# RWKV chunk scan: the triangular inverse is folded into the key rows and the R0 term before the per-chunk recurrence

A Trainium2 kernel in Tile, reviewed for correctness before it was run.

## The reference

~~~python
import math
import jax, jax.numpy as jnp
from jax import lax
import numpy as np
D_MODEL = 1024
BATCH = 1
SEQ = 1024
DEPTH = 1
DEC_BATCH = 8
DEC_SEQ = 4
PAST_LEN = 256
PAGE_SIZE = 128
R_HEADS = 8
R_HD = 64
R_WIDTH = R_HEADS * R_HD
LORA_W = 64
LORA_A = 64
SHIFT_COLS = 3 * R_WIDTH + LORA_W + LORA_A
GN_EPS = 64e-5
A_GROUPS = ((128, 1), (512, 4), (2048, 16))
N_GROUPS = 3
A_HEADS = 4
A_HD = 128
A_QKV_W = N_GROUPS * A_HEADS * A_HD
A_WIDTH = A_HEADS * A_HD
N_IN = SHIFT_COLS + R_WIDTH + 3 * A_QKV_W + A_WIDTH + 2 * D_MODEL
ALPHA = (2 * DEPTH) ** 0.25
BETA = (8 * DEPTH) ** -0.25
LN_EPS = 1e-5
NEG = -1e30
kernel_name = "rwkv7_dilated_attn_hybrid_step"
F32 = jnp.float32
def _split(t, sizes):
    return jnp.split(t, [int(s) for s in np.cumsum(sizes)[:-1]], axis=-1)
def layer_norm(x, g, b):
    xf = x.astype(F32)
    mu = jnp.mean(xf, -1, keepdims=True)
    var = jnp.mean(jnp.square(xf - mu), -1, keepdims=True)
    return ((xf - mu) * lax.rsqrt(var + LN_EPS) * g.astype(F32) + b.astype(F32)).astype(x.dtype)
def rwkv_mix(zs, z_gate, wkv0, w0, w_w2, a0, w_a2, k_k, k_a, r_k, lnx_g, lnx_b):
    B, T, _ = zs.shape
    r, k, v, wd, ad = _split(zs.astype(F32), [R_WIDTH, R_WIDTH, R_WIDTH, LORA_W, LORA_A])
    w = -jax.nn.softplus(-(w0.astype(F32) + jnp.tanh(wd) @ w_w2.astype(F32))) - 0.5
    decay = jnp.exp(-jnp.exp(w))
    a = jax.nn.sigmoid(a0.astype(F32) + ad @ w_a2.astype(F32))
    kk = (k * k_k.astype(F32)).reshape(B, T, R_HEADS, R_HD)
    kk = kk / jnp.maximum(jnp.linalg.norm(kk, axis=-1, keepdims=True), 1e-12)
    k = k * (1.0 + (a - 1.0) * k_a.astype(F32))
    hs = lambda t: t.reshape(B, T, R_HEADS, R_HD)
    r, decay, k, v, a = hs(r), hs(decay), hs(k), hs(v), hs(a)
    xs = tuple(jnp.moveaxis(t, 1, 0) for t in (r, decay, k, v, kk, a))
    def step(S, inp):
        r_t, w_t, k_t, v_t, kk_t, a_t = inp
        sa = jnp.einsum('bhvk,bhk->bhv', S, -kk_t)
        S = (S * w_t[:, :, None, :] + sa[..., None] * (kk_t * a_t)[:, :, None, :]
             + v_t[..., None] * k_t[:, :, None, :])
        return S, jnp.einsum('bhvk,bhk->bhv', S, r_t)
    S_fin, o = lax.scan(step, wkv0.astype(F32), xs)
    o = jnp.moveaxis(o, 0, 1)
    mu = jnp.mean(o, -1, keepdims=True)
    var = jnp.mean(jnp.square(o - mu), -1, keepdims=True)
    o = ((o - mu) * lax.rsqrt(var + GN_EPS)).reshape(B, T, R_WIDTH) * lnx_g.astype(F32) + lnx_b.astype(F32)
    bonus = (jnp.sum(r * k * r_k.astype(F32), -1, keepdims=True) * v).reshape(B, T, R_WIDTH)
    y = (o + bonus) * jax.nn.silu(z_gate.astype(F32))
    return y.astype(zs.dtype), S_fin.astype(wkv0.dtype)
def dilated_attn_prompt(q, k, v, d, span):
    B, S, H, E = q.shape
    L = -(-S // d)
    nb = -(-L // span)
    Lp = nb * span
    pad = Lp * d - S
    def to_blocks(t):
        t = jnp.pad(t, ((0, 0), (0, pad), (0, 0), (0, 0)))
        t = jnp.swapaxes(t.reshape(B, Lp, d, H, E), 1, 2)
        return t.reshape(B, d, nb, span, H, E)
    def with_prev(t):
        prev = jnp.pad(t[:, :, :-1], ((0, 0), (0, 0), (1, 0), (0, 0), (0, 0), (0, 0)))
        return jnp.concatenate([prev, t], axis=3)
    qb = to_blocks(q)
    kc, vc = with_prev(to_blocks(k)), with_prev(to_blocks(v))
    s = jnp.einsum('bdnqhe,bdnkhe->bdnhqk', qb, kc).astype(F32) * (1.0 / math.sqrt(E))
    i = jnp.arange(span)[:, None]
    j = jnp.arange(2 * span)[None, :]
    dist = span + i - j
    valid = (dist >= 0) & (dist <= span)
    first = (jnp.arange(nb)[:, None, None] == 0) & (j[None] < span)
    valid = valid[None] & ~first
    s = jnp.where(valid[None, None, :, None], s, NEG)
    m = jnp.max(s, -1, keepdims=True)
    p = jnp.exp(s - m)
    l = jnp.sum(p, -1)
    o = jnp.einsum('bdnhqk,bdnkhe->bdnqhe', p, vc.astype(F32))
    o = o / jnp.swapaxes(l, 3, 4)[..., None]
    lse = jnp.swapaxes(m[..., 0] + jnp.log(l), 3, 4)
    def from_blocks(t):
        rest = t.shape[4:]
        t = jnp.swapaxes(t.reshape((B, d, Lp) + rest), 1, 2)
        return t.reshape((B, Lp * d) + rest)[:, :S]
    return from_blocks(o), from_blocks(lse)
def dilated_attn_cached(q, k, v, buf, d, span):
    B, T, H, E = q.shape
    Wb = buf.shape[1]
    kall = jnp.concatenate([buf[:, :, 0].astype(k.dtype), k], axis=1)
    vall = jnp.concatenate([buf[:, :, 1].astype(v.dtype), v], axis=1)
    idx = Wb + jnp.arange(T)[:, None] - jnp.arange(span + 1)[None, :] * d
    valid = idx >= 0
    idxc = jnp.maximum(idx, 0)
    kg = jnp.take(kall, idxc, axis=1)
    vg = jnp.take(vall, idxc, axis=1)
    s = jnp.einsum('bthe,btjhe->bthj', q, kg).astype(F32) * (1.0 / math.sqrt(E))
    s = jnp.where(valid[None, :, None, :], s, NEG)
    m = jnp.max(s, -1, keepdims=True)
    p = jnp.exp(s - m)
    l = jnp.sum(p, -1)
    o = jnp.einsum('bthj,btjhe->bthe', p, vg.astype(F32)) / l[..., None]
    return o, m[..., 0] + jnp.log(l)
def layer(x, shift_prev, wkv0, kv_bufs, w_in, b_gate, mu_shift, w0, w_w2, a0, w_a2, k_k, k_a, r_k,
          lnx_g, lnx_b, w_oa, w_ob, w_out, ln_g, ln_b):
    B, T, _ = x.shape
    h = x @ w_in
    zs, z_r, q, k, v, z_a, g_r, g_a = _split(
        h, [SHIFT_COLS, R_WIDTH, A_QKV_W, A_QKV_W, A_QKV_W, A_WIDTH, D_MODEL, D_MODEL])
    prev = jnp.concatenate([shift_prev[:, None].astype(zs.dtype), zs[:, :-1]], axis=1)
    zs_mixed = zs + mu_shift * (prev - zs)
    y_r, wkv_new = rwkv_mix(zs_mixed, z_r, wkv0, w0, w_w2, a0, w_a2, k_k, k_a, r_k, lnx_g, lnx_b)
    q = q.reshape(B, T, N_GROUPS, A_HEADS, A_HD)
    k = k.reshape(B, T, N_GROUPS, A_HEADS, A_HD)
    v = v.reshape(B, T, N_GROUPS, A_HEADS, A_HD)
    outs, lses, new_kv = [], [], []
    for g, (win, dil) in enumerate(A_GROUPS):
        span = win // dil
        qg, kg, vg = q[:, :, g], k[:, :, g], v[:, :, g]
        if kv_bufs is None:
            o, lse = dilated_attn_prompt(qg, kg, vg, dil, span)
            keep = min(win, T)
            new_kv.append(jnp.stack([kg[:, T - keep:], vg[:, T - keep:]], axis=2))
        else:
            o, lse = dilated_attn_cached(qg, kg, vg, kv_bufs[g], dil, span)
            new_kv.append(jnp.stack([kg, vg], axis=2))
        outs.append(o)
        lses.append(lse)
    wts = jax.nn.softmax(jnp.stack(lses, 0), axis=0)
    o = jnp.einsum('gbth,gbthe->bthe', wts, jnp.stack(outs, 0))
    y_a = (o.reshape(B, T, A_WIDTH) * jax.nn.silu(z_a.astype(F32))).astype(x.dtype)
    gate_r = jax.nn.sigmoid(g_r + b_gate[:D_MODEL])
    gate_a = jax.nn.sigmoid(g_a + b_gate[D_MODEL:])
    mix = gate_r * (y_r @ w_oa) + gate_a * (y_a @ w_ob)
    y = layer_norm(ALPHA * x + mix @ w_out, ln_g, ln_b)
    return y, new_kv, wkv_new, zs[:, -1]
def setup_inputs(seed: int = 0) -> dict:
    key = jax.random.key(seed)
    ks = jax.random.split(key, 32)
    n = lambda i, shape: jax.random.normal(ks[i], shape, F32)
    L = DEPTH
    col_scale = np.ones((N_IN,), np.float32)
    col_scale[2 * R_WIDTH:3 * R_WIDTH] = BETA
    v0 = SHIFT_COLS + R_WIDTH + 2 * A_QKV_W
    col_scale[v0:v0 + A_QKV_W] = BETA
    wb = [min(w, PAST_LEN) for (w, _) in A_GROUPS]
    return {
        "x_prompt": n(0, (BATCH, SEQ, D_MODEL)),
        "x_sample": n(1, (DEC_BATCH, DEC_SEQ, D_MODEL)),
        "cache_kv_g1": n(2, (L, DEC_BATCH, wb[0], 2, A_HEADS, A_HD)),
        "cache_kv_g2": n(3, (L, DEC_BATCH, wb[1], 2, A_HEADS, A_HD)),
        "cache_kv_g3": n(4, (L, DEC_BATCH, wb[2], 2, A_HEADS, A_HD)),
        "state_rwkv_wkv": 0.5 * n(5, (L, DEC_BATCH, R_HEADS, R_HD, R_HD)),
        "state_rwkv_shift": n(6, (L, DEC_BATCH, SHIFT_COLS)),
        "w_in": n(7, (L, D_MODEL, N_IN)) * (D_MODEL ** -0.5) * jnp.asarray(col_scale),
        "b_gate": 0.1 * n(8, (L, 2 * D_MODEL)),
        "mu_shift": jax.random.uniform(ks[9], (L, SHIFT_COLS), F32),
        "w0": jax.random.uniform(ks[10], (L, R_WIDTH), F32, -3.0, 1.0),
        "w_w2": n(11, (L, LORA_W, R_WIDTH)) * (LORA_W ** -0.5),
        "a0": 0.5 * n(12, (L, R_WIDTH)),
        "w_a2": n(13, (L, LORA_A, R_WIDTH)) * (LORA_A ** -0.5),
        "k_k": 0.85 + 0.05 * n(14, (L, R_WIDTH)),
        "k_a": 1.0 + 0.05 * n(15, (L, R_WIDTH)),
        "r_k": 0.1 * n(16, (L, R_HEADS, R_HD)),
        "lnx_g": 1.0 + 0.05 * n(17, (L, R_WIDTH)),
        "lnx_b": 0.02 * n(18, (L, R_WIDTH)),
        "w_oa": n(19, (L, R_WIDTH, D_MODEL)) * (R_WIDTH ** -0.5),
        "w_ob": n(20, (L, A_WIDTH, D_MODEL)) * (A_WIDTH ** -0.5),
        "w_out": n(21, (L, D_MODEL, D_MODEL)) * (D_MODEL ** -0.5) * BETA,
        "ln_g": 1.0 + 0.05 * n(22, (L, D_MODEL)),
        "ln_b": 0.02 * n(23, (L, D_MODEL)),
    }
def reference(x_prompt, x_sample, cache_kv_g1, cache_kv_g2, cache_kv_g3, state_rwkv_wkv, state_rwkv_shift,
              w_in, b_gate, mu_shift, w0, w_w2, a0, w_a2, k_k, k_a, r_k, lnx_g, lnx_b,
              w_oa, w_ob, w_out, ln_g, ln_b):
    xp, xs = x_prompt, x_sample
    Bp = xp.shape[0]
    kv1p, kv1s, kv2p, kv2s, kv3p, kv3s = [], [], [], [], [], []
    wkvp, wkvs, shp, shs = [], [], [], []
    for l in range(DEPTH):
        wts = (w_in[l], b_gate[l], mu_shift[l], w0[l], w_w2[l], a0[l], w_a2[l], k_k[l], k_a[l], r_k[l],
               lnx_g[l], lnx_b[l], w_oa[l], w_ob[l], w_out[l], ln_g[l], ln_b[l])
        shift0 = jnp.zeros((Bp, SHIFT_COLS), xp.dtype)
        wkv0 = jnp.zeros((Bp, R_HEADS, R_HD, R_HD), state_rwkv_wkv.dtype)
        xp, kv_p, s_p, sh_p = layer(xp, shift0, wkv0, None, *wts)
        xs, kv_s, s_s, sh_s = layer(xs, state_rwkv_shift[l], state_rwkv_wkv[l],
                                    (cache_kv_g1[l], cache_kv_g2[l], cache_kv_g3[l]), *wts)
        kv1p.append(kv_p[0]); kv2p.append(kv_p[1]); kv3p.append(kv_p[2])
        kv1s.append(kv_s[0]); kv2s.append(kv_s[1]); kv3s.append(kv_s[2])
        wkvp.append(s_p); wkvs.append(s_s); shp.append(sh_p); shs.append(sh_s)
    return (xp, xs, jnp.stack(kv1p), jnp.stack(kv1s), jnp.stack(kv2p), jnp.stack(kv2s),
            jnp.stack(kv3p), jnp.stack(kv3s), jnp.stack(wkvp), jnp.stack(wkvs), jnp.stack(shp), jnp.stack(shs))
_drawn_inputs = setup_inputs
def setup_inputs(seed=0):
    import zlib
    import numpy as np
    out = dict(_drawn_inputs(seed))
    spreads = {}
    factors = {'cache_kv_g1': 4.056,
     'cache_kv_g2': 6.054,
     'cache_kv_g3': 8.0,
     'b_gate': 8.0,
     'k_k': 13.905,
     'lnx_g': 7.474,
     'lnx_b': 28.673,
     'w_ob': 3.139,
     'ln_b': 2.913,
     'r_k': 3.765}
    for name, (base, spread) in spreads.items():
        noise = np.random.default_rng([zlib.crc32(name.encode()), seed]).standard_normal(out[name].shape)
        drawn = base * np.exp(spread * noise) if base else spread * noise
        out[name] = __import__('jax').numpy.asarray(drawn.astype(out[name].dtype))
    for name, factor in factors.items():
        out[name] = (out[name] * factor).astype(out[name].dtype)
    return out
~~~

## The kernel before

This version passed the check below.

Parts that the change does not touch are left out, as marked.

~~~python
import itertools
import math
from contextlib import ExitStack
import numpy as np
import concourse.bass as bass
import concourse.tile as tile
from concourse import mybir
from concourse._compat import with_exitstack
F32 = mybir.dt.float32
F32R = mybir.dt.float32r
I32 = mybir.dt.int32
AF = mybir.ActivationFunctionType
ALU = mybir.AluOpType
AX = mybir.AxisListType
P = 128
D = 1024
KT = D // P
SEQ = 1024
NB = 8
NT = 4
NS = NB * NT
TOK = SEQ + NS
CH = TOK // 3
NCOL = 9344
PJ = 4
PIECE = 3
D_PN, D_KR, D_AT, D_G, D_W, D_INV, D_UP = 0.65, 1.81, 7.0, 0.2, 2.09, 0.9, 14.4
D_PM, D_HOP, D_ST, D_GN, D_IN, D_WU = 0.53, 0.99, 1.54, 12.6, 11.0, 0.48
RS = 8
CDEC = math.exp(-0.5)
ALPHA = 2.0 ** 0.25
SCALE = 1.0 / math.sqrt(128.0)
NEG = -1e30
GN_EPS = 64e-5
LN_EPS = 1e-5
Q0, K0, V0 = 2176, 3712, 5248
ZA0, GR0, GA0 = 6784, 7296, 8320
def _constants():
    r = np.arange(P)
    ident = np.eye(P, dtype=np.float32)
    bones = (r[:, None] // 64 == r[None, :] // 64).astype(np.float32)
    cm = []
# ... lines 43 to 53 left out
    xinit = (np.arange(32)[None, None, :] == 4 * c1 + q).astype(np.float32).reshape(P, 256)
    cst = np.concatenate([ident, bones, cm[0], cm[1], rmask, xinit], 1)
    cst2 = np.concatenate([prev, cur, m3], 1)
    return np.ascontiguousarray(cst, np.float32), np.ascontiguousarray(cst2, np.float32)
# ... lines 58 to 65 left out
SMASK = _sample_mask()
XI0 = 1024
@with_exitstack
def tile_layer(ctx: ExitStack, tc: tile.TileContext, A: dict, O: list):
    nc = tc.nc
    V, S, G, T, SP = nc.vector, nc.scalar, nc.gpsimd, nc.tensor, nc.sync
    PSUM = bass.MemoryType.PSUM
    cpool = ctx.enter_context(tc.tile_pool(name="cpool", bufs=1))
    xpool = ctx.enter_context(tc.tile_pool(name="xpool", bufs=1))
    wpool = ctx.enter_context(tc.tile_pool(name="wpool", bufs=2))
    pspool = ctx.enter_context(tc.tile_pool(name="pspool", bufs=1, space=PSUM))
    dpool = ctx.enter_context(tc.tile_pool(name="dpool", bufs=1, space=bass.MemoryType.DRAM))
    uid = [0]
    def mk(pool, shape, tag, bufs=None, dt=F32):
        uid[0] += 1
        return pool.tile(list(shape), dt, tag=tag, name=f"{tag}_{uid[0]}", bufs=bufs)
    def ps(tag, cols=512, parts=P):
        pool = pspool if tag == "pj" else pp[0]
        return mk(pool, [parts, cols], tag, {"pj": PJ, "sc": 2, "g": 6 - PJ, "s": 1, "t": 2, "o": 1}[tag])
    ident = mk(cpool, [P, P], "ident")[:]
    def load_x(pool, i):
        n = P if i < 8 else NS
# ... lines 88 to 92 left out
    rp = rw_stack.enter_context(tc.tile_pool(name="rp", bufs=1))
    pp = [rw_stack.enter_context(tc.tile_pool(name="pp1", bufs=1, space=PSUM))]
    cst = mk(rp, [P, XI0 - P], "cst")
    bones, rmask = cst[:, 0:128], cst[:, 384:896]
    cmask = cst[:, 128:384].rearrange("p (a b) -> p a b", a=2)
    SP.dma_start(ident, A["cst"][:, 0:P])
    xload = [load_x(rp, i) for i in range(3)]
    prow = mk(rp, [P, P], "so", 1)
# ... lines 101 to 107 left out
    def put_x(i, xt):
        n = P if i < 8 else NS
        sl = slice(i * P, i * P + n)
        for h in range(2):
            b = ps(("g", "sc")[h])
            bv = b.rearrange("p (k t) -> p k t", k=4)[:, :, :n]
            for k in range(4):
                kk = 4 * h + k
                T.transpose(bv[:, k, :], xt[:n, kk * P : (kk + 1) * P], ident[:n, :n])
            hi = xhi[h][:, :, sl]
            S.activation(hi, bv, AF.Copy)
            V.tensor_tensor(xlo[h][:, :, sl], bv, hi.bitcast(F32), ALU.subtract)
    def rsqrt(y, x, t):
# ... lines 121 to 125 left out
    def load_w(src, n=4):
# ... lines 127 to 129 left out
        lo = mk(wpool, [P, n, P], "wlo", 3, dt=F32R)
        S.activation(hi[:], raw[:], AF.Copy)
        V.tensor_tensor(lo[:], raw[:], hi.bitcast(F32)[:], ALU.subtract)
        return hi, lo
    def w_cols(c0):
        return A["w_in"][0, :, c0 : c0 + P].rearrange("(k p) c -> p k c", p=P)
    def mm3(out, w, hi, lo, first=True, last=True, part=range(12)):
        for n in part:
            wi, x = ((0, hi), (1, hi), (0, lo))[n // 4]
# ... lines 139 to 156 left out
    def silu(dst):
        def consume(c, b):
            t, t2 = mk(rp, [P, CH], "zt", 2), mk(rp, [P, CH], "zt", 2)
            S.activation(t2[:], b[:], AF.Tanh, scale=0.5)
            V.scalar_tensor_tensor(t[:], t2[:], 1.0, b[:], ALU.add, ALU.mult)
            SP.dma_start(dst[:, c * CH : (c + 1) * CH], t[:])
# ... lines 163 to 170 left out
    for c in range(3):
# ... lines 172 to 176 left out
        if c == 2:
            prm = mk(cpool, [P, 57], "prm")
            b = ps("g")
            T.transpose(b[:, 0:57], prow[0:57, :], ident[:57, :57])
            V.tensor_copy(prm[:], b[:, 0:57])
    srow = mk(rp, [P, P], "so", 1)
# ... lines 183 to 188 left out
    b = ps("g")
    T.transpose(b[:, 0:104], srow[0:104, :], ident[:104, :104])
    V.tensor_copy(shT[:], b[:, 0:104])
    shT = shT.rearrange("p (b s) -> p b s", s=13)
# ... lines 193 to 200 left out
    llo = mk(rp, [P, 512], "llo", dt=F32R)
    S.activation(lhi[:], lraw, AF.Copy)
    V.tensor_tensor(llo[:], lraw, lhi.bitcast(F32)[:], ALU.subtract)
    sM = mk(cpool, [P, 13, NS], "sM")
    zl = mk(cpool, [P, 9, 13], "zl")
    npr = lambda c: CH if c < 2 else SEQ - 2 * CH
    def shifted(s, M):
        mu, om = prm[:, MU + s : MU + s + 1], der[:, OMM + s : OMM + s + 1]
        lst = mk(rp, [P, 2], "lst", 2)
        def consume(c, b):
            n, t0 = npr(c), c * CH
            S.activation(M[:, t0 : t0 + n], b[:, 0:n], AF.Copy, scale=om)
            V.scalar_tensor_tensor(M[:, t0 + 1 : t0 + n], b[:, 0 : n - 1], mu, M[:, t0 + 1 : t0 + n], ALU.mult, ALU.add)
            if c:
# ... lines 215 to 217 left out
            else:
                bs = b[:, n:CH].rearrange("p (b t) -> p b t", t=NT)
                ms = sM[:, s, :].rearrange("p (b t) -> p b t", t=NT)
                S.activation(sM[:, s, :], b[:, n:CH], AF.Copy, scale=om)
                V.scalar_tensor_tensor(ms[:, :, 1:NT], bs[:, :, 0 : NT - 1], mu, ms[:, :, 1:NT], ALU.mult, ALU.add)
                V.scalar_tensor_tensor(ms[:, :, 0], shT[:, :, s], mu, ms[:, :, 0], ALU.mult, ALU.add)
# ... lines 224 to 233 left out
    for src, sl in ((lor[:], slice(0, SEQ)), (sM[:, 12, :], slice(SEQ, TOK))):
        S.activation(lorh[:, sl], src, AF.Copy)
        V.tensor_tensor(lorl[:, sl], src, lorh[:, sl].bitcast(F32), ALU.subtract)
    def lora(outs, sl):
# ... lines 238 to 243 left out
    def gate(dst, col):
        def consume(c, b):
            t = mk(rp, [P, CH], "zt", 2)
            S.activation(t[:], b[:], AF.Tanh, scale=0.5, bias=der[:, HB + col : HB + col + 1])
            SP.dma_start(dst[:, c * CH : (c + 1) * CH], t[:])
        return consume
    def unit(j, hf, Mr, Mk, Mv, st, out):
# ... lines 251 to 253 left out
        sq = t_()
        S.activation(sq[:], Mk[:, sl], AF.Square, scale=prm[:, KK + j : KK + j + 1])
        pn = ps("g")
        for c2 in range(4):
            T.matmul(pn[:, 2 * c2 : 2 * c2 + 2], sq[:, c2 * P : (c2 + 1) * P], bones[:, 0:P:64], start=True, stop=True)
        yield (0.4, 0.0)
        nt = mk(rp, [P, 24], "nt", 1)
# ... lines 261 to 268 left out
        sg = t_()
        S.activation(sg[:], pw[:], AF.Tanh, scale=0.5, bias=der[:, HW0 + j : HW0 + j + 1])
        ta = t_()
        S.activation(ta[:], pa[:], AF.Tanh, scale=0.5, bias=der[:, HA0 + j : HA0 + j + 1])
        V.tensor_scalar(sg[:], sg[:], 1.0, None, ALU.add)
        lam = t_()
        V.tensor_tensor_scan(lam[:], rmask, sg[:], 0.0, ALU.mult, ALU.add)
        while done["scan"] < 2 * j + hf - 1:
            yield None
        E = mk(rp, [P, 8, 65], "E", 2)
        G.memset(E[:, :, 0:1], 1.0)
        S.activation(E[:, :, 1:65], lam.rearrange("p (a b) -> p a b", a=8), AF.Exp, scale=-0.5 * CDEC)
        Ei = t_()
        S.activation(Ei[:], lam[:], AF.Exp, scale=0.5 * CDEC)
        Ev = E.rearrange("p (a b) c -> p a b c", b=2)
        yield (0.0, D_KR)
        pn = ps("g")
        for c2 in range(4):
            T.transpose(pn[:, c2 * P : (c2 + 1) * P], rb[:, c2 * P : (c2 + 1) * P], ident)
        kkn = t_()
        V.scalar_tensor_tensor(kkn[:], Mk[:, sl], prm[:, KK + j : KK + j + 1], pn[:], ALU.mult, ALU.mult)
        KR = mk(rp, [P, 4, 4, 64], "KR", 2)
        V.tensor_tensor(KR[:, :, 1:3, :], c2p(kkn), Ev[:, :, :, 0:64], ALU.mult)
        V.tensor_tensor(KR[:, :, 0:4:3, :], c2p(Mr[:, sl]), Ev[:, :, :, 1:65], ALU.mult)
        bt = t_()
        V.scalar_tensor_tensor(bt[:], ta[:], 1.0, kkn[:], ALU.add, ALU.mult)
        f2 = t_()
        S.activation(f2[:], ta[:], AF.Identity, scale=der[:, KAH + j : KAH + j + 1], bias=der[:, KA2 + j : KA2 + j + 1])
        k2 = t_()
        V.tensor_tensor(k2[:], Mk[:, sl], f2[:], ALU.mult)
        BK = mk(rp, [P, 4, 4, 64], "BK", 1)
        V.scalar_tensor_tensor(BK[:, :, 1:3, :], c2p(bt), 0.5, c2p(Ei), ALU.mult, ALU.mult)
        V.tensor_tensor(BK[:, :, 0:4:3, :], c2p(k2), c2p(Ei), ALU.mult)
        rk = t_()
        V.scalar_tensor_tensor(rk[:], Mr[:, sl], prm[:, RK + j : RK + j + 1], k2[:], ALU.mult, ALU.mult)
        done["prep"] += 1
        yield (0.45, D_AT)
        AT = mk(rp, [P, 2, 8, P], "AT", 2)
        for h in range(2):
            pA = [ps("g") for e in range(2)]
            for q in range(4):
                c = 4 * h + q
                for e in range(2):
                    rows = slice(64 * e, 64 * e + 64)
                    T.matmul(
                        pA[e][:, q * P : (q + 1) * P],
                        BK[rows, c // 2, 2 * (c % 2) : 2 * (c % 2) + 2, :],
                        KR[rows, c // 2, 2 * (c % 2) : 2 * (c % 2) + 2, :],
                        start=True, stop=True,
                    )
            for e in range(2):
                V.tensor_tensor(
                    AT[:, e, 4 * h : 4 * h + 4, :].rearrange("p (a b) c -> p a b c", b=2),
                    pA[e].rearrange("p (a b c) -> p a b c", a=2, b=2),
                    cmask.unsqueeze(1).to_broadcast([P, 2, 2, P]),
                    ALU.mult,
                )
            yield (1.7, D_G)
        masked.append((j, hf, AT))
        while done["norm"] < 2 * j + hf - 1:
            yield None
        bon = t_("bon", 2)
        pb = ps("g")
        T.matmul(pb[:], bones, rk[:], start=True, stop=True)
        V.tensor_tensor(bon[:], pb[:], Mv[:, sl], ALU.mult)
        yield (0.85, D_G)
        W = mk(rp, [P, 8, P], "W", 2)
        pv = ps("g")
        for c2 in range(4):
            T.transpose(pv[:, c2 * P : (c2 + 1) * P], Mv[:, 512 * hf + c2 * P : 512 * hf + (c2 + 1) * P], ident)
        for p in range(2):
            rows = slice(64 * p, 64 * p + 64)
            S.activation(W[rows, p::2, :], pv[rows, :].rearrange("p (a b) -> p a b", a=4), AF.Copy)
        yield (0.45, D_G)
        BT = mk(rp, [P, 8, P], "BT", 2)
        for h in range(2):
            pt = ps("g")
            for q in range(4):
                c = 4 * h + q
                T.transpose(pt[:, q * P : (q + 1) * P], BK[:, c // 2, 2 * (c % 2) : 2 * (c % 2) + 2, :], ident)
            S.activation(BT[:, 4 * h : 4 * h + 4, :], pt.rearrange("p (a b) -> p a b", a=4), AF.Copy)
            yield (0.45, D_W)
        R0 = mk(rp, [P, 4, P], "R0", 2)
        pr = ps("g")
        for c2 in range(4):
            for e in range(2):
                for p in range(2):
                    u, v = slice(64 * (1 - p), 64 * (1 - p) + 64), slice(64 * p, 64 * p + 64)
                    T.matmul(
                        pr[u, c2 * P + 64 * e : c2 * P + 64 * e + 64], AT[v, e, 2 * c2 + p, u], W[v, 2 * c2 + p, 64 * e : 64 * e + 64],
                        start=True, stop=True,
                    )
        S.activation(R0[:], pr.rearrange("p (a b) -> p a b", a=4), AF.Copy)
        yield (1.0, D_G)
        out.append((j, hf, KR, AT, W, BT, R0, E, bon, st))
    def inverse(j, hf, AT, out):
        Yd = mk(dpool, [2, 2, 2, 4, 32, 32], f"Yd{j}{hf}")
        Xd = mk(dpool, [2, 2, 2, 4, 32, 32], f"Xd{j}{hf}")
        blk = lambda p, b, w: AT[64 * (1 - p) + 32 * b : 64 * (1 - p) + 32 * b + 32, w, p::2, 64 * (1 - p) + 32 * b : 64 * (1 - p) + 32 * b + 32]
        for p in range(2):
            for b in range(2):
                SP.dma_start(Yd[p, b].rearrange("e c j i -> j e c i"), blk(p, b, slice(0, 2)))
        Y = mk(rp, [P, 32, 32], "Y", 1)
        for q in range(4):
            SP.dma_start(Y[32 * q : 32 * q + 32], Yd.rearrange("p b e c j i -> (p b e c) j i"))
        X = mk(rp, [P, 8, 32], "X", 1)
        SP.dma_start(X[:], A["cst"][:, XI0:].rearrange("p (a b) -> p a b", a=8))
        for r in range(31):
            m, n = r // 4 + 1, 31 - r
            tm = mk(rp, [P, 80], "tm", 2)[:, 0 : m * n].rearrange("p (a b) -> p a b", a=m)
            V.tensor_tensor(
                tm, Y[:, r : r + 1, r + 1 : 32].to_broadcast([P, m, n]), X[:, 0:m, r : r + 1].to_broadcast([P, m, n]), ALU.mult
            )
            V.tensor_tensor(X[:, 0:m, r + 1 : 32], X[:, 0:m, r + 1 : 32], tm, ALU.subtract)
            if r % 2:
                yield (0.0, D_INV)
        for q in range(4):
            SP.dma_start(
                Xd.rearrange("p b e c (a q) i -> q (p b e c) a i", q=4)[q],
                X[32 * q : 32 * q + 32],
            )
        out.append((Xd, blk))
    def scan(j, hf, KR, AT, W, BT, R0, E, bon, st, Xd, blk, out):
        T1 = mk(rp, [P, 8, 32], "T1", 1)
        quads = [(p, 64 * (1 - p), n, n // 4, 2 * (n % 4) + p) for p in range(2) for n in range(8)]
        for p in range(2):
            u = 64 * (1 - p)
            for b in (1, 0):
                SP.dma_start(blk(p, b, slice(0, 2)), Xd[p, b].rearrange("e c j i -> j e c i"))
            V.transpose(T1[u : u + 32], AT[u : u + 32, :, p::2, u : u + 32])
        both = [quads[8 * p + n] for n in range(8) for p in range(2)]
        pm = ps("sc")
        for _, u, n, e, c in both:
            T.matmul(
                pm[u + 32 : u + 64, 32 * n : 32 * n + 32], AT[u : u + 32, e, c, u + 32 : u + 64], T1[u : u + 32, n, :],
                start=True, stop=True,
            )
        for p in range(2):
            u = 64 * (1 - p)
            S.activation(T1[u + 32 : u + 64], pm[u + 32 : u + 64, 0:256].rearrange("p (a b) -> p a b", a=8), AF.Copy, scale=-1.0)
        yield (0.5, D_PM)
        pg = ps("sc")
        for _, u, n, e, c in both:
            T.matmul(
                pg[u : u + 32, 32 * n : 32 * n + 32], T1[u + 32 : u + 64, n, :], AT[u + 32 : u + 64, e, c, u + 32 : u + 64],
                start=True, stop=True,
            )
        for p in range(2):
            u = 64 * (1 - p)
            S.activation(
                AT[u : u + 32, :, p::2, u + 32 : u + 64], pg[u : u + 32, 0:256].rearrange("p (a b c) -> p a b c", a=2, b=4), AF.Copy
            )
        yield (0.6, D_PM)
        Ot = mk(rp, [P, 4, P], "Ot", 2)
        for c in range(8):
            p, c2 = c % 2, c // 2
            u, v = slice(64 * (1 - p), 64 * (1 - p) + 64), slice(64 * p, 64 * p + 64)
            S0, S1 = st[c % 2], st[1 - c % 2]
            SD = mk(rp, [P, P], "SD", 1)
            S.activation(SD[:], S0[:], AF.Copy, scale=E[:, c, 64:65])
            pr = ps("sc")
            T.matmul(pr[:, 0:P], KR[:, c2, 2 * p : 2 * p + 2, :], S0[:], start=True, stop=True)
            R = mk(rp, [P, P], "R", 1)
            V.tensor_tensor(R[u], pr[u, 0:P], R0[u, c2, :], ALU.add)
            S.activation(Ot[v, c2, :], pr[v, 0:P], AF.Copy)
            yield (0.2, D_HOP)
            pu = ps("sc")
            for e in range(2):
                T.matmul(pu[u, 64 * e : 64 * e + 64], AT[u, e, c, u], R[u, 64 * e : 64 * e + 64], start=True, stop=True)
            S.activation(W[u, c, :], pu[u, 0:P], AF.Copy, scale=-1.0)
            yield 0.4, D_WU
            pS = ps("sc")
            T.matmul(pS[:, 0:P], BT[:, c, :], W[:, c, :], start=True, stop=True)
            for e in range(2):
                d = slice(64 * e, 64 * e + 64)
                V.scalar_tensor_tensor(S1[d, d], pS[d, d], E[d, c, 64:65], SD[d, d], ALU.mult, ALU.add)
            yield (0.2, D_ST)
        po = ps("g")
        for c in range(8):
            c2, v = c // 2, slice(64 * (c % 2), 64 * (c % 2) + 64)
            for e in range(2):
                T.matmul(
                    po[v, c2 * P + 64 * e : c2 * P + 64 * e + 64], AT[:, e, c, v], W[:, c, 64 * e : 64 * e + 64],
                    start=True, stop=True,
                )
        V.tensor_tensor(Ot[:], Ot[:], po.rearrange("p (a b) -> p a b", a=4), ALU.add)
        yield (2.0, 0.0)
        out.append((j, hf, Ot, bon))
    def norm(j, hf, Ot, bon):
        sl = slice(512 * hf, 512 * hf + 512)
        t_ = lambda tag, n: mk(rp, [P, 512], tag, n)
        Og = Ot.rearrange("p a (b c) -> p (a b) c", b=2)
        m8 = mk(rp, [P, 8], "m8", 1)
        V.tensor_reduce(m8[:], Og, AX.X, ALU.add)
        V.tensor_scalar(m8[:], m8[:], 1.0 / 64.0, None, ALU.mult)
        V.tensor_tensor(Og, Og, m8.unsqueeze(2).to_broadcast([P, 8, 64]), ALU.subtract)
        sq = t_("sz", 2)
        S.activation(sq[:], Ot.rearrange("p a b -> p (a b)"), AF.Square)
        v8 = mk(rp, [P, 8], "v8", 1)
        V.tensor_reduce(v8[:], sq.rearrange("p (a b) -> p a b", a=8), AX.X, ALU.add)
        V.tensor_scalar(v8[:], v8[:], 1.0 / 64.0, GN_EPS, ALU.mult, ALU.add)
        nt = mk(rp, [P, 24], "nt", 1)
        r8 = nt[:, 0:8]
        rsqrt(r8, v8[:], nt[:, 8:16])
        V.tensor_tensor(Og, Og, r8.unsqueeze(2).to_broadcast([P, 8, 64]), ALU.mult)
        yield (0.0, D_GN)
        po = ps("g")
        for c2 in range(4):
            T.transpose(po[:, c2 * P : (c2 + 1) * P], Ot[:, c2, :], ident)
        y = Ot.rearrange("p a b -> p (a b)")
        S.activation(y, po[:], AF.Identity, scale=prm[:, LG + j : LG + j + 1], bias=prm[:, LB + j : LB + j + 1])
        V.tensor_tensor(y, y, bon[:], ALU.add)
        sz = t_("sz", 2)
        SP.dma_start(sz[:], zd[j, :, sl])
        V.tensor_tensor(y, y, sz[:], ALU.mult)
        SP.dma_start(yd[j, :, sl], y)
    def state_out(j, st):
        b = ps("g")
        T.transpose(b[:, 0:P], st[0][:], ident)
        so = mk(rp, [P, P], "so", 1)
        S.activation(so[:], b[:, 0:P], AF.Copy)
        for e in range(2):
            d = slice(64 * e, 64 * e + 64)
            S.dma_start(O[8][0, 0, 2 * j + e], so[d, d])
    fill = [(1664 + P * f, silu(zd[f])) for f in range(1, 4)]
    fill += [(GR0 + P * f, gate(gd[f], f)) for f in range(16)]
    fill += [(ZA0 + P * f, silu(zd[4 + f])) for f in range(4)]
    pbc = lambda o: prm[:, o : o + 4].unsqueeze(2).to_broadcast([P, 4, NS])
    dbc = lambda o: der[:, o : o + 4].unsqueeze(2).to_broadcast([P, 4, NS])
    bns = mk(cpool, [P, 4, NS], "bns")
    vd = mk(dpool, [8, NS, 6, 64], "vd")
    def sample_rows():
        sgs, tas, nS, tS = (mk(rp, [P, 512], "t", 6)[:, 0:P].rearrange("p (a b) -> p a b", a=4) for _ in range(4))
        rS, kS_, vS_ = (sM[:, 4 * i : 4 * i + 4, :] for i in range(3))
        bs = [ps("g") for half in range(2)]
        for j in range(4):
            lora([(bs[half][:, NS * j : NS * j + NS], half, j) for half in range(2)], slice(SEQ, TOK))
        yield 0.6, D_G
        for b, dst, off in ((bs[0], sgs, HW0), (bs[1], tas, HA0)):
            for j in range(4):
                S.activation(dst[:, j, :], b[:, NS * j : NS * j + NS], AF.Tanh, scale=0.5, bias=der[:, off + j : off + j + 1])
        vec = mk(rp, [P, SEQ], "m", 4)[:, 0 : 24 * NS].rearrange("p (a b c) -> p a b c", a=6, b=4)
        V.tensor_scalar(sgs, sgs, 1.0, None, ALU.add)
        S.activation(vec[:, 0], sgs, AF.Exp, scale=-0.5 * CDEC)
        G.tensor_tensor(vec[:, 1], kS_, pbc(KK), ALU.mult)
        G.tensor_tensor(tS, vec[:, 1], vec[:, 1], ALU.mult)
        yield 0.0, 2.0
        b = ps("g")
        T.matmul(b[:, 0:P], bones, tS.rearrange("p a b -> p (a b)"), start=True, stop=True)
        nf = lambda a: a.rearrange("p a b -> p (a b)")
        V.tensor_scalar(nf(nS), b[:, 0:P], 1e-24, None, ALU.max)
        rS2 = mk(rp, [P, 512], "t", 6)
        rsqrt(rS2[:, 0:P], nf(nS), rS2[:, P : 2 * P])
        G.tensor_tensor(vec[:, 1], vec[:, 1], rS2[:, 0:P].rearrange("p (a b) -> p a b", a=4), ALU.mult)
        V.scalar_tensor_tensor(vec[:, 2], tas, 1.0, vec[:, 1], ALU.add, ALU.mult)
        V.tensor_scalar(vec[:, 2], vec[:, 2], 0.5, None, ALU.mult)
        G.tensor_tensor(vec[:, 3], tas, dbc(KAH), ALU.mult)
        G.tensor_tensor(vec[:, 3], vec[:, 3], dbc(KA2), ALU.add)
        G.tensor_tensor(vec[:, 3], vec[:, 3], kS_, ALU.mult)
        G.tensor_copy(vec[:, 4], rS)
        G.tensor_copy(vec[:, 5], vS_)
        G.tensor_tensor(tS, rS, vec[:, 3], ALU.mult)
        G.tensor_tensor(tS, tS, pbc(RK), ALU.mult)
        yield 0.2, 4.0
        b = ps("g")
        T.matmul(b[:, 0:P], bones, tS.rearrange("p a b -> p (a b)"), start=True, stop=True)
        V.tensor_tensor(bns[:], b[:, 0:P].rearrange("p (a b) -> p a b", a=4), vS_, ALU.mult)
        vt = mk(rp, [P, SEQ], "m", 4)[:, 0 : 6 * P].rearrange("p (a b) -> p a b", a=6)
        for h in range(2):
            yield 0.3, 1.0
            b = ps("g")
            for i in range(3):
                T.transpose(b[:, i * P : (i + 1) * P], vec[:, 3 * h + i].rearrange("p a b -> p (a b)"), ident)
            S.activation(vt[:, 3 * h : 3 * h + 3, :], b[:, 0 : 3 * P].rearrange("p (a b) -> p a b", a=3), AF.Copy)
        for hh in range(8):
            src = vt[NS * (hh // 2) : NS * (hh // 2) + NS, :, 64 * (hh % 2) : 64 * (hh % 2) + 64]
            SP.dma_start(vd[hh], src)
        yield 0.3, 1.0
        b = ps("g")
        T.transpose(b[0:117, 0:P], zl.rearrange("p a b -> p (a b)"), ident)
        zo = mk(rp, [P, P], "so", 1)
        V.tensor_copy(zo[0:117, :], b[0:117, 0:P])
        SP.dma_start(O[10][0, 0].rearrange("(a b) -> a b", b=P), zo[0:13, :])
        SP.dma_start(O[11][0].rearrange("s (a b) -> (s a) b", b=P), zo[13:117, :])
    pairs, ready, masked, inv, looped = {}, [], [], [], []
    done = {"unit": 0, "prep": 0, "scan": 0, "inv": 0, "norm": 0}
    def pair_tiles():
        for j in range(4):
            M, st = {}, [mk(rp, [P, P], f"st{i}", 2) for i in range(2)]
            for t in st:
                G.memset(t[:], 0.0)
            for c0, i, o in ((512, 1, 4), (0, 0, 0), (1024, 2, 8)):
                yield (lambda: True) if i == 1 else (lambda: done["prep"] >= 2 * j)
                M[i] = mk(rp, [P, SEQ], "m", 4)
                yield from project_steps(c0 + P * j, shifted(o + j, M[i]), PIECE)
            pairs[j] = M, st
    def products():
        pt = pair_tiles()
        gate_ = next(pt)
        while gate_ or fill:
            if gate_ and gate_():
# ... lines 570 to 633 left out
    stash = ctx.enter_context(tc.tile_pool(name="stash", bufs=1))
    qS, kS, vS = (mk(stash, [P, 4, 3, NS], n) for n in ("qS", "kS", "vS"))
    hd_stack = ctx.enter_context(ExitStack())
    sp = hd_stack.enter_context(tc.tile_pool(name="sp", bufs=1))
    ap = hd_stack.enter_context(tc.tile_pool(name="ap", bufs=1))
    pp[0] = hd_stack.enter_context(tc.tile_pool(name="pp2", bufs=1, space=PSUM))
# ... lines 640 to 654 left out
    def rec_step(t, w):
        Ss, kv, vv, oo = (rec[n] for n in ("S", "kv", "vv", "oo"))
        part = slice(8 * w, 8 * w + 8)
        R = Ss[:, part, :]
# ... lines 659 to 676 left out
    def rec_out():
# ... lines 678 to 697 left out
        for j in range(4):
            T.transpose(b[:, NS * j : NS * j + NS], og[:, 2 * j : 2 * j + 2, :], ident[0:NS, 0:NS])
        yS = mk(sp, [P, 4, NS], "yS")
        zS = mk(sp, [P, 4, NS], "zS")
# ... lines 702 to 707 left out
    DIL = (1, 4, 16)
    def classes(t, d):
        return t.rearrange("p (c i) -> p c i", c=d)
    def keep(tiles, tag, bufs, d, stash):
        def consume(c, b):
# ... lines 713 to 716 left out
            S.activation(
                classes(dst[:], d)[:, :, t0 // d : (t0 + n) // d], b[:, 0:n].rearrange("p (i c) -> p c i", c=d), AF.Copy
            )
            if c == 2:
# ... lines 721 to 733 left out
    def attend(h, g, qT, kT, vT, ml, os_):
# ... lines 735 to 758 left out
        def old_keys():
            st["bt"] = mk(ap, [P, SEQ], "bt", 1)
            w = len(kb) * P
            src = kT.rearrange("p (b x) -> p b x", b=8)[:, kb[0] : 8 : kb[1] - kb[0] if len(kb) > 1 else 1, :]
            V.transpose(st["bt"][:, 0:w].rearrange("p (b x) -> p b x", x=P), src)
        def old_keys_out():
# ... lines 765 to 769 left out
        def scores(blocks):
# ... lines 771 to 779 left out
            for i, n, r in parts:
                T.matmul(r, qT[:, i * P : (i + 1) * P], kT[:, keys[i][0] * P : keys[i][0] * P + n], start=True, stop=True)
            for i, n, r in parts:
                V.tensor_tensor_reduce(
                    out=Sm[:, i, 0:n], in0=r, in1=m3 if g == 2 else m12[:, 256 - n : 256], scale=1.0,
                    scalar=NEG, op0=ALU.add, op1=ALU.max, accum_out=ml[:, g, 0, i : i + 1],
                )
            nm = mk(ap, [P, 4], "nm", 2)
            V.tensor_scalar(nm[:, 0 : len(blocks)], ml[:, g, 0, blocks[0] : blocks[-1] + 1], -SCALE, None, ALU.mult)
            for x, i in enumerate(blocks):
                n = P * len(keys[i])
                S.activation(
                    Sm[:, i, 0:n], Sm[:, i, 0:n], AF.Exp, scale=SCALE, bias=nm[:, x : x + 1], accum_out=ml[:, g, 1, i : i + 1]
                )
        pieces = [(i, m, ks[m]) for i, ks in enumerate(keys) for m in range(len(ks))]
        def turn(x):
            part = pieces[x : x + 4]
            b = ps("t")
            for n, (i, m, _) in enumerate(part):
                T.transpose(b[:, n * P : (n + 1) * P], st["Sm"][:, i, m * P : (m + 1) * P], ident)
            PT = mk(ap, [P, 512], "PT", 2)
            w = len(part) * P
            if (x // 4) % 2:
                S.activation(PT[:, 0:w], b[:, 0:w], AF.Copy)
            else:
                V.tensor_copy(PT[:, 0:w], b[:, 0:w])
            st["PT", x] = PT
        def weigh(x):
            PT = st["PT", x]
            for n, (i, m, kb_) in enumerate(pieces[x : x + 4]):
# ... lines 810 to 818 left out
                if i % 4 == 3 and m == len(keys[i]) - 1:
                    S.activation(o[:, (i // 4) * 512 : (i // 4 + 1) * 512], po[:], AF.Copy)
        def both(f, g_):
            return lambda: (f(), g_())
        n = 4 if g == 2 else 2
        sc = [(lambda i: lambda: scores(list(range(i, i + n))))(i) for i in range(0, 8, n)]
        steps += [values, sc[0], values_out, sc[1], values_in] + sc[2:] + [old_keys]
        xs = list(range(0, len(pieces), 4))
        last = old_keys_out
# ... lines 828 to 867 left out
    def s_scores(h, g, Sa, sm):
# ... lines 869 to 878 left out
        def score(u, q):
# ... lines 880 to 883 left out
            for i in range(nb):
                bb = 4 * u + nb * q + i
                s_, r = bb // 4, slice(32 * (bb % 4), 32 * (bb % 4) + 32)
                T.matmul(
                    st["b"][r, s_ * n : s_ * n + n], qS[:, h, g, :], kt[:, i * n : i * n + n],
                    start=True, stop=True, tile_position=(0, r.start),
                )
        def mask():
            if g == 0:
                Sa[0] = mk(sp, [P, 2, 460], "Sa")
            V.tensor_tensor_reduce(
                out=Sa[0][:, :, off : off + n], in0=st["b"][:, 0 : 2 * n].rearrange("p (s n) -> p s n", s=2),
                in1=smask[:, off : off + n].unsqueeze(1).to_broadcast([P, 2, n]), scale=1.0,
                scalar=NEG, op0=ALU.add, op1=ALU.max, accum_out=sm[:, g : g + 1],
            )
        def new():
            b = ps("s")
            for bb in range(NB):
                s_, r = bb // 4, slice(32 * (bb % 4), 32 * (bb % 4) + 32)
                for gg in range(3):
                    T.matmul(
                        b[r, 12 * s_ + 4 * gg : 12 * s_ + 4 * gg + 4], qS[:, h, gg, :], kS[:, h, gg, 4 * bb : 4 * bb + 4],
                        start=True, stop=True, tile_position=(0, r.start),
                    )
            V.tensor_tensor_reduce(
                out=Sa[0][:, :, 448:460], in0=b[:, 0:24].rearrange("p (s n) -> p s n", s=2),
                in1=smask[:, 448:460].unsqueeze(1).to_broadcast([P, 2, 12]), scale=1.0,
                scalar=NEG, op0=ALU.add, op1=ALU.max, accum_out=sm[:, 3:4],
            )
            V.tensor_reduce(sm[:, 4:5], sm[:, 0:4], AX.X, ALU.max)
            V.tensor_scalar(sm[:, 4:5], sm[:, 4:5], -SCALE, None, ALU.mult)
            for s_ in range(2):
                S.activation(Sa[0][:, s_], Sa[0][:, s_], AF.Exp, scale=SCALE, bias=sm[:, 4:5], accum_out=sm[:, 5 + s_ : 6 + s_])
            V.reciprocal(sm[:, 5:7], sm[:, 5:7])
        steps, last = [], None
# ... lines 919 to 927 left out
    def s_values(h, Sa, sm):
        st = {}
        def turn_new():
            kvn = st["kvn"] = mk(sp, [96, 2, P], "kvn", 1)
            b = ps("t")
            for i, src in enumerate((kS, vS)):
                T.transpose(b[0:96, i * P : (i + 1) * P], src[:, h], ident)
            S.activation(kvn[:], b[0:96, 0 : 2 * P].rearrange("p (a b) -> p a b", a=2), AF.Copy)
            for g in range(3):
                SP.dma_start(O[3 + 2 * g][0].rearrange("b t w h e -> (b t) w h e")[:, :, h, :], kvn[32 * g : 32 * g + 32])
# ... lines 938 to 941 left out
        def turn(s_):
            if s_ == 0:
                st["PT"] = [mk(sp, [P, 512], "KT", 2).rearrange("p (a b) -> p a b", a=4) for _ in range(2)]
            PT = st["PT"][s_]
            b = ps("t")
            for i in range(4):
                w = min(P, 460 - i * P)
                T.transpose(b[0:w, i * P : (i + 1) * P], Sa[0][:, s_, i * P : i * P + w], ident)
            if s_:
                V.tensor_copy(PT[:, 0:3], b[:, 0:384].rearrange("p (a b) -> p a b", a=3))
                V.tensor_copy(PT[0:76, 3], b[0:76, 384:512])
            else:
                S.activation(PT[:, 0:3], b[:, 0:384].rearrange("p (a b) -> p a b", a=3), AF.Copy)
                S.activation(PT[0:76, 3], b[0:76, 384:512], AF.Copy)
        def pv(bb, i, v, first, last):
            s_, r = bb // 4, slice(32 * (bb % 4), 32 * (bb % 4) + 32)
            n = v.shape[0]
            T.matmul(st["po"][s_][r, 0:P], st["PT"][s_][0:n, i, r], v, start=first, stop=last, tile_position=(0, r.start))
        def pv0():
            st["po"] = [ps("o"), ps("s")]
            c = cache(0, 1, h, 0)
            for bb in range(NB):
                pv(bb, 0, c[:, bb, :], True, False)
        def pv1(u):
            c = cache(1, 1, h, u)
# ... lines 967 to 969 left out
        def pv2():
            c = st["c3"]
            for bb in range(NB):
                pv(bb, 3, c[0:76, bb, :], False, True)
            on = st["on"] = mk(sp, [P, 2, P], "son", 1)
            for s_ in range(2):
                V.tensor_scalar(on[:, s_], st["po"][s_][:, 0:P], sm[:, 5 + s_ : 6 + s_], None, ALU.mult)
        def out():
            b = ps("t")
            for s_ in range(2):
                T.transpose(b[:, s_ * P : (s_ + 1) * P], st["on"][:, s_], ident)
            zs = mk(sp, [P, 2, NS], "zs", 1)
            SP.dma_start(zs[:, 0], zd[4 + h, :, SEQ:TOK])
# ... lines 983 to 987 left out
    def stats(h, g, ml, N):
        if g == 0:
            b = ps("t")
            T.transpose(b[0:16, 0:P], ml[:, 0].rearrange("p s b -> p (s b)"), ident)
            mt = mk(ap, [16, P], "mt", 2)
            S.activation(mt[:], b[0:16, 0:P], AF.Copy)
            for s_ in range(2):
                SP.dma_start(N[:, s_, 0, :], mt[8 * s_ : 8 * s_ + 8, :].rearrange("b (w x) -> b w x", x=16))
# ... lines 996 to 1007 left out
    def combine(h, N, os_):
        M = mk(ap, [64, 16], "nM", 1)
# ... lines 1010 to 1012 left out
        V.tensor_tensor(E3[:], N[:, 0], M.unsqueeze(1).to_broadcast([64, 3, 16]), ALU.subtract)
        S.activation(E3[:], E3[:], AF.Exp, scale=SCALE)
        V.tensor_tensor(N[:, 1], N[:, 1], E3[:], ALU.mult)
        V.tensor_tensor(M[:], N[:, 1, 0, :], N[:, 1, 1, :], ALU.add)
# ... lines 1017 to 1048 left out
    for h in range(4):
        ml = mk(ap, [P, 3, 2, 8], "ml", 2)
        N = mk(ap, [64, 2, 3, 16], "N", 2)
# ... lines 1052 to 1080 left out
    def split(raw, hi, lo):
        S.activation(hi, raw, AF.Copy)
        V.tensor_tensor(lo, raw, hi.bitcast(F32), ALU.subtract)
    def load_y(b, hi, lo, stage, n):
# ... lines 1085 to 1116 left out
    op = ctx.enter_context(tc.tile_pool(name="op", bufs=1, reuse_waits="tile"))
# ... lines 1118 to 1136 left out
    CUT = 704
# ... lines 1138 to 1168 left out
_INS = ["x_prompt", "x_sample", "cache_kv_g1", "cache_kv_g2", "cache_kv_g3", "state_rwkv_wkv", "state_rwkv_shift",
        "w_in", "b_gate", "mu_shift", "w0", "w_w2", "a0", "w_a2", "k_k", "k_a", "r_k", "lnx_g", "lnx_b",
        "w_oa", "w_ob", "w_out", "ln_g", "ln_b"]
_KV = [(1, 1, 128, 2, 4, 128), (1, NB, NT, 2, 4, 128), (1, 1, 512, 2, 4, 128), (1, NB, NT, 2, 4, 128),
       (1, 1, SEQ, 2, 4, 128), (1, NB, NT, 2, 4, 128)]
_OUTS = [(1, SEQ, D), (NB, NT, D)] + _KV + [(1, 1, 8, 64, 64), (1, NB, 8, 64, 64), (1, 1, 1664), (1, NB, 1664)]
def kernel(**inputs):
# ... lines 1176 to 1181 left out
    ins = {
        n: nc.dram_tensor(f"in_{n}_dram", a.shape, mybir.dt.from_np(a.dtype), kind="ExternalInput").ap() for n, a in data.items()
    }
    outs = [nc.dram_tensor(f"out_{i}_dram", s, F32, kind="ExternalOutput").ap() for i, s in enumerate(_OUTS)]
# ... lines 1186 to 1190 left out
~~~

## The change

The serial part of the scan used to spend three PE steps per chunk: the product with the state, the product with the inverted triangle, and the state update. The change applies the inverse ahead of the loop to all eight chunks at once. It transposes the kk rows of `KR`, multiplies them by the inverse held in `AT[u, e, c, u]`, and writes the negated result back into `KR`. `R0` gets the same treatment, so inside the loop one add of `pr[u]` and `R0[u]` gives `W[u]` directly and one PE round trip per chunk disappears.

~~~diff
--- before.py
+++ after.py
@@ -396,8 +396,15 @@
             for b in (1, 0):
                 SP.dma_start(blk(p, b, slice(0, 2)), Xd[p, b].rearrange("e c j i -> j e c i"))
             V.transpose(T1[u : u + 32], AT[u : u + 32, :, p::2, u : u + 32])
         both = [quads[8 * p + n] for n in range(8) for p in range(2)]
+        pk = ps("sc")
+        for c2 in range(4):
+            T.transpose(pk[:, c2 * P : (c2 + 1) * P], KR[:, c2, 1:3, :], ident)
+        kT = mk(rp, [P, 4, P], "t", 6)
+        for p in range(2):
+            u, v = slice(64 * (1 - p), 64 * (1 - p) + 64), slice(64 * p, 64 * p + 64)
+            S.activation(kT[u], pk[v, :].rearrange("p (a b) -> p a b", a=4), AF.Copy)
         pm = ps("sc")
         for _, u, n, e, c in both:
             T.matmul(
                 pm[u + 32 : u + 64, 32 * n : 32 * n + 32], AT[u : u + 32, e, c, u + 32 : u + 64], T1[u : u + 32, n, :],
@@ -418,8 +425,28 @@
             S.activation(
                 AT[u : u + 32, :, p::2, u + 32 : u + 64], pg[u : u + 32, 0:256].rearrange("p (a b c) -> p a b c", a=2, b=4), AF.Copy
             )
         yield (0.6, D_PM)
+        chunks = [(c // 2, c % 2, e) for c2 in range(4) for e in range(2) for c in (2 * c2, 2 * c2 + 1)]
+        pk = [ps("sc") for p in range(2)]
+        for c2, p, e in chunks:
+            u = slice(64 * (1 - p), 64 * (1 - p) + 64)
+            T.matmul(
+                pk[p][64 * e : 64 * e + 64, 64 * c2 : 64 * c2 + 64],
+                kT[u, c2, 64 * e : 64 * e + 64], AT[u, e, 2 * c2 + p, u], start=True, stop=True,
+            )
+        for p in range(2):
+            S.activation(KR[:, :, 1 + p, :], pk[p][:, 0:256].rearrange("p (a b) -> p a b", a=4), AF.Copy, scale=-1.0)
+        yield (1.3, 0.0)
+        pu = ps("sc")
+        for c2, p, e in chunks:
+            u = slice(64 * (1 - p), 64 * (1 - p) + 64)
+            T.matmul(
+                pu[u, c2 * P + 64 * e : c2 * P + 64 * e + 64],
+                AT[u, e, 2 * c2 + p, u], R0[u, c2, 64 * e : 64 * e + 64], start=True, stop=True,
+            )
+        S.activation(R0[:], pu.rearrange("p (a b) -> p a b", a=4), AF.Copy, scale=-1.0)
+        yield (1.3, D_PM)
         Ot = mk(rp, [P, 4, P], "Ot", 2)
         for c in range(8):
             p, c2 = c % 2, c // 2
             u, v = slice(64 * (1 - p), 64 * (1 - p) + 64), slice(64 * p, 64 * p + 64)
@@ -427,17 +454,11 @@
             SD = mk(rp, [P, P], "SD", 1)
             S.activation(SD[:], S0[:], AF.Copy, scale=E[:, c, 64:65])
             pr = ps("sc")
             T.matmul(pr[:, 0:P], KR[:, c2, 2 * p : 2 * p + 2, :], S0[:], start=True, stop=True)
-            R = mk(rp, [P, P], "R", 1)
-            V.tensor_tensor(R[u], pr[u, 0:P], R0[u, c2, :], ALU.add)
+            V.tensor_tensor(W[u, c, :], pr[u, 0:P], R0[u, c2, :], ALU.add)
             S.activation(Ot[v, c2, :], pr[v, 0:P], AF.Copy)
             yield (0.2, D_HOP)
-            pu = ps("sc")
-            for e in range(2):
-                T.matmul(pu[u, 64 * e : 64 * e + 64], AT[u, e, c, u], R[u, 64 * e : 64 * e + 64], start=True, stop=True)
-            S.activation(W[u, c, :], pu[u, 0:P], AF.Copy, scale=-1.0)
-            yield 0.4, D_WU
             pS = ps("sc")
             T.matmul(pS[:, 0:P], BT[:, c, :], W[:, c, :], start=True, stop=True)
             for e in range(2):
                 d = slice(64 * e, 64 * e + 64)
~~~

## The check

The check is the build for the chip, then a run in the instruction-level simulator with its race detector on. The run must end, and the outputs must be finite and agree with the reference within bounds. The ways it can end:

A. it passes
B. a data race: two accesses to the same memory (SBUF, PSUM or DRAM) that nothing orders, a PSUM bank conflict among them
C. a semaphore race: a wait that different increments can meet, or an increment or clear that is not ordered with a wait and can change what the wait sees
D. deadlock or hang: instructions wait on each other for ever, whether the build finds the cycle, the simulator stops, or the run times out
E. NaN or inf turns up in an output or on the way
F. wrong values: finite, but they differ from the reference by more than the check allows
G. a read of memory that was never written or still holds another tile's data, or an access out of bounds
H. the build refuses the kernel: no space, an operand or instruction that the hardware rules do not allow, or a check of the builder such as low-precision accumulation
I. the chip stops the program with an error

## The review, before the run

**Algebra.** The old loop formed `W[u] = -X^T (KK^T S0 + R0)`, with X = `AT[u, e, c, u]` used as lhsT. The new `pk[p]` is kT^T·X, that is K'[f,i] = Σ_j kk_j[f]·X[j,i], negated on evacuation. `KR^T S0` then yields -X^T KK^T S0. The new `pu` is X^T R0, also negated. The sum equals the old W. Both signs are applied once, and the r rows (`KR` slots 0 and 3) stay untouched for `Ot[v]`.

**Layout.**
- `KR[:, c2, 1:3, :]` holds kk of the even chunk, then of the odd chunk. Its transpose puts even time on partitions 0:64 and odd on 64:128.
- For p=0, `kT[u] = pk[v]` moves 0:64 to 64:128. For p=1 it moves 64:128 to 0:64. Both match the rows of `AT[u, ...]`.
- The write back to `KR[:, :, 1 + p, :]` returns each parity to its own slot.
- Head e uses features 64e:64e+64 and its own X, which agrees with the block-diagonal state.
- `chunks` covers 4×2×2 = 16 triples, each once.

**Completeness of writes.** `pk[p][:, 0:256]` gets 4 column blocks on two 64-partition halves. `pu` gets all 512 columns on both halves. Both halves of `kT` are written. `start=True` clears written bits over a bank and quadrant but leaves data, the same pattern as the `R0` product in `unit`.

**PE tiles and banks.** In each `pk[p]` the row tile is fixed by p (64 or 0), so different row tiles never write one bank and quadrant. In `pu` the parities write different partition halves. This matters because the Trainium skill's PSUM page reports a collision for two row tiles on one bank × quadrant.

**PSUM slots.** Tag "sc" has 2 slots. The transpose `pk` and `pm` take both. `pg` waits for one of them to be drained, `pk` by the `kT` copies, which need `KR` and a slot of tag "t". The pair `pk = [ps("sc") for p in range(2)]` needs both slots, and `pm` and `pg` are already drained by their activations. No yield falls between the first matmul and the evacuation of the pair. The following `pu` reuses a drained slot.

**SBUF slots.** This is the least trusted place, because `kT` joins tag "t" (6 slots) and lives across two yields.
- `unit` holds about four at its visible peak: ta, Ei, bt, f2, or rb, sg, ta, lam earlier. The lines around `rb` are hidden.
- `sample_rows` holds about four by last use, since sgs is dead before `rS2`.
- With `kT` that makes about five.
- The readers of `kT` themselves need only `kT`, `AT` and "sc" slots, and none of their operands is a later "t" tile, so it is likely to drain.

`kT` has the same 512 fp32 per partition as the other tiles of its tag, and dropping tag "R" frees space.

**Ordering.** `KR` is rewritten after the transposes read it and before the loop reads it. The `AT` products in `unit` came earlier. `R0` is overwritten after `pu` read it. These are all tile accesses that Tile tracks. `E`, `KR` and `AT` have two buffers, and the `done["scan"]` wait still covers the longer use of `KR`. `AT[u, ..., u]` is complete before use: the diagonal blocks arrive by DMA, the off-diagonal block by the `pg` activation, and the lower part is masked to zero.

**Operand rules.** The `kT` activation reads partitions 0:64 and writes 64:128, or the reverse. Starts 0 and 64 with 64 lanes lie on quadrant bounds, and input and output carry separate addresses. `W[u, c, :]` has one PSUM input and one SBUF input, and `R0[u]` starts where the output does.

**Numerics.** Everything is fp32. K' mixes kk·E values bounded by 1 with entries of a unit-triangular inverse built from masked, decaying products. The large `Ei` factors do not enter K'. Error stays of the same order as before.

**Yields.** The tuples keep the existing form, and `(x, 0.0)` already appears elsewhere.

Chances: A 87%, B 2%, C 1%, D 3%, E 1%, F 3%, G 1%, H 2%, I 0%.

Forecast: A

## The result

The version passed the check. It also gave the right result on a Trainium2 chip.

## An earlier try

An earlier version of this change failed with a data race:

~~~text
PsumBankConflict: PSUM bank conflict (core 0): PE WRITE(sc_282_1676) and the earlier PE WRITE(sc_282_1676) both use PSUM bank 6, partitions 0-31, and nothing orders them: the earlier instruction is PE instruction #909 and engine PE is only synchronized with PE instructions through #904. PSUM collision: two Tensor Engine matmuls from different row tiles (stationary operands at SBUF partitions 64 and 0, tiling mode 64x64) write the same PSUM bank quadrant (partitions 0-63 and 0-63) without ordering. The PE array runs different row tiles of one tiling mode concurrently; on trn2 this is NRT error 1004 (PSUM_COLLISION) at 4 or more fp32 columns per matmul and silently wrong sums at 1-2 columns. Order the two with a semaphore wait, or put them on different banks. (neuron-cc's scheduler fences such pairs, in a pass concourse does not run; Tile serializes the accesses to each PSUM bank.)
[cut]
~~~

From that version to this one:

~~~diff
--- before.py
+++ after.py
@@ -421,26 +421,27 @@
                 start=True, stop=True,
             )
         for p in range(2):
             u = 64 * (1 - p)
             S.activation(
                 AT[u : u + 32, :, p::2, u + 32 : u + 64], pg[u : u + 32, 0:256].rearrange("p (a b c) -> p a b c", a=2, b=4), AF.Copy
             )
         yield (0.6, D_PM)
         chunks = [(c // 2, c % 2, e) for c2 in range(4) for e in range(2) for c in (2 * c2, 2 * c2 + 1)]
-        pk = ps("sc")
+        pk = [ps("sc") for p in range(2)]
         for c2, p, e in chunks:
             u = slice(64 * (1 - p), 64 * (1 - p) + 64)
             T.matmul(
-                pk[64 * e : 64 * e + 64, c2 * P + 64 * p : c2 * P + 64 * p + 64],
+                pk[p][64 * e : 64 * e + 64, 64 * c2 : 64 * c2 + 64],
                 kT[u, c2, 64 * e : 64 * e + 64], AT[u, e, 2 * c2 + p, u], start=True, stop=True,
             )
-        S.activation(KR[:, :, 1:3, :], pk.rearrange("p (a b c) -> p a b c", a=4, b=2), AF.Copy, scale=-1.0)
+        for p in range(2):
+            S.activation(KR[:, :, 1 + p, :], pk[p][:, 0:256].rearrange("p (a b) -> p a b", a=4), AF.Copy, scale=-1.0)
         yield (1.3, 0.0)
         pu = ps("sc")
         for c2, p, e in chunks:
             u = slice(64 * (1 - p), 64 * (1 - p) + 64)
             T.matmul(
                 pu[u, c2 * P + 64 * e : c2 * P + 64 * e + 64],
                 AT[u, e, 2 * c2 + p, u], R0[u, c2, 64 * e : 64 * e + 64], start=True, stop=True,
             )
         S.activation(R0[:], pu.rearrange("p (a b) -> p a b", a=4), AF.Copy, scale=-1.0)
~~~

## Which parts matter

Each of these was run through the same check:

- the change without its part at lines 422 to 422 (from `Ot = mk(rp, [P, 4, P], "Ot", 2)`) of the kernel before: gave wrong values ("output 0 (1, 1024, 1024): relative error 3.160e-01 (under 2e-2 is asked for); farthest at (0, 774, 312): -1.4255832433700562 for 0.3888612389564514 / output 1 (8, 4, 1024): relative error 2.216e-06 (under 2e-2 is asked for); farthest at (3, 1, 252): -3.4594030380249023 for -3.4594197273254395 / output 2 (1, 1, 128, 2, 4, 128): relative error 5.902e-07 (under 2e-2 is asked for); farthest at (0, 0, 28, 0, 3, 12): -4.667735576629639 for -4.667741298675537")
- the change without its part at lines 431 to 439 (from `R = mk(rp, [P, P], "R", 1)`) of the kernel before: gave wrong values ("output 0 (1, 1024, 1024): relative error 2.807e-01 (under 2e-2 is asked for); farthest at (0, 774, 312): -1.2644484043121338 for 0.3888612389564514 / output 1 (8, 4, 1024): relative error 2.216e-06 (under 2e-2 is asked for); farthest at (3, 1, 252): -3.4594030380249023 for -3.4594197273254395 / output 2 (1, 1, 128, 2, 4, 128): relative error 5.902e-07 (under 2e-2 is asked for); farthest at (0, 0, 28, 0, 3, 12): -4.667735576629639 for -4.667741298675537")

## Why

**PE row tiles and PSUM banks.** The earlier try settles this place. Its folding product used one `pk = ps("sc")` for both parities. The stationary operand `kT[u, c2, 64 * e : 64 * e + 64]` starts at partition 64 for p=0 and at 0 for p=1. The output partitions `64 * e : 64 * e + 64` do not depend on p.

In `chunks`, the triples (c2, 0, e) and (c2, 1, e) stand next to each other. So two row tiles wrote the same bank and partitions back to back, in different columns. The report fits this: "stationary operands at SBUF partitions 64 and 0, tiling mode 64x64" and "partitions 0-63 and 0-63". Both writes are PE instructions in program order, and no semaphore lies between them. Disjoint columns do not help.

The passing version uses `pk = [ps("sc") for p in range(2)]` and writes `pk[p][...]`. A tile of 512 fp32 columns fills one bank, so within this product each bank sees a single row tile, and its matmuls need no wait between them on that account.

**Why `pu` could stay in one bank.** There the output rows are `pu[u, ...]`, and the operands `AT[u, ...]` and `R0[u, ...]` start at the same `u`. Row tile 64 writes partitions 64-127 and row tile 0 writes 0-63. These are different quadrants, so one bank serves both parities. Writing that output at rows set by `e` should recreate the conflict (not run).

**The algebra.** The inverse must be applied exactly once and the sign flipped exactly once. The new block multiplies both the kk rows of `KR` and `R0` by `AT[u, e, c, u]` with `scale=-1.0`. The loop then only adds: `V.tensor_tensor(W[u, c, :], pr[u, 0:P], R0[u, c2, :], ALU.add)`.

- Without the inserted block, the inverse and sign are missing. Output 0 has relative error 3.160e-01.
- With the block but the old loop body, both are applied twice. Output 0 has relative error 2.807e-01.

In both runs outputs 1 and 2 stay accurate, which fits a fault confined to the prompt scan. The errors of the later outputs are not printed.

**Slots.** Tag "sc" has two slots. The pair takes both, and the tiles before it (`pm`, `pg`) are read only by activations that need no further "sc" tile. `pu` takes a slot once a `KR` activation has drained it. `kT` shares the six slots of tag "t"; its readers' own operands are `kT` and `AT`, not a later "t" tile, and they need "sc" slots. The build and the run show no deadlock, but not how many "t" slots are spare.

**Overwrites in place.** `KR` and `R0` are written over their own inputs. The transposes of `KR[:, c2, 1:3, :]` precede its rewrite, and the `pu` matmuls precede the rewrite of `R0`. These are ordinary tile dependencies, which Tile orders. The r rows, slots 0 and 3 of `KR`, are not touched.

**Not settled.** No run isolates the `kT` half swap, the slot counts or the size of the rounding error. For the rounding error, the pass shows that the outputs stay within the check's bounds, not how far the error moved. Whether the shorter loop is faster is not shown.

## On a chip

A run on a Trainium2 chip is reported with the right result, so in that run the chip bears out the simulator for this version. How the earlier try behaves on a chip is not run; the tool message and the Trainium skill's PSUM page say that two row tiles of one tiling mode writing one bank and quadrant without ordering raise error 1004 at four or more fp32 columns per matmul, or give silently wrong sums at one or two columns.

## The review in hindsight

The forecast was right. The deciding step was "In each `pk[p]` the row tile is fixed by p (64 or 0), so different row tiles never write one bank and quadrant", followed by the separate check that `pu` splits by partition halves. The first is the property the earlier try lacked, and it was read from the operand starts, the output rows and the PSUM tile that each matmul writes; the earlier try had the same starts and rows in that product, but one tile. The algebra step, with "Both signs are applied once", is borne out by the pass together with the two runs with a part left out, though neither run separates the sign from the inverse.

Three smaller points are weaker. "the longer use of `KR`" is inaccurate: the old loop already read `KR` in every chunk, so its last use did not move. The numerics paragraph says that the error stays of the same order, which no line shown proves, and `Ei` does enter the inverse through `BK` and `AT`. For the completeness of `AT[u, ..., u]` a shorter argument was at hand: the old loop read the same block at a later point, and no write to `AT` lies between the new reads and the old ones.

The review called the "t" slots the least trusted place. The riskier place, judged by the earlier try, was the PSUM bank of the folding product, which the review had already closed.

## What to carry to other kernels

When a batch of small matmuls shares a PSUM tile, list for each one the start partition of its stationary operand and the partitions of its output. Two different row tiles of one tiling mode must not meet in one bank and quadrant without a wait or an explicit drain, even in disjoint columns; in this kernel separate banks served for `pk` and separate output quadrants for `pu`. When a linear factor is moved out of a loop, check that it and its sign are applied exactly once, and that every additive term, here both the kk rows of `KR` and `R0`, receives it.
